# A change to a kernel

A Trainium2 kernel in raw Bass. Each change is traced through the code before it is run; then its result is given, and at the end why.

## The inputs

From the reference program:

~~~python
D_MODEL = 1024
BATCH = 1
SEQ = 512
DEPTH = 2
HEAD_DIM = 64
SSD_WIDTH = D_MODEL // 2
SSD_HEADS = SSD_WIDTH // HEAD_DIM
SSD_GROUPS = 2
SSD_STATE = 128
SSD_CONV = 4
SSD_CHUNK = 128
SSD_CONV_DIM = SSD_WIDTH + 2 * SSD_GROUPS * SSD_STATE
SB_WIDTH = D_MODEL // 4
SB_HEADS = SB_WIDTH // HEAD_DIM
SB_BLOCK = 128
NSA_WIDTH = D_MODEL // 4
NSA_HEADS = NSA_WIDTH // HEAD_DIM
CMP_LEN = 32
CMP_STRIDE = 16
SEL_BLOCK = 64
SEL_TOPK = 16
WINDOW = 512
NSA_QBLOCK = 128
FORCE_SCORE = 1e9
MIX_WIDTH = SSD_WIDTH + SB_WIDTH + NSA_WIDTH
ROT_DIM = HEAD_DIM // 4
ROPE_THETA = 500000.0
PEER_HEADS = 8
N_KEYS = 128
N_EXPERTS = N_KEYS * N_KEYS
PEER_TOPK = 16
PEER_QDIM = 256
PEER_TOKEN_BLOCK = 128
NORM_EPS = 1e-6
IN_SIZES = (SSD_WIDTH, SSD_CONV_DIM, SSD_HEADS, 3 * SB_WIDTH, NSA_WIDTH, 6 * HEAD_DIM, 3 * NSA_HEADS)
IN_DIM = sum(IN_SIZES)
IN_SPLITS = tuple(sum(IN_SIZES[:i + 1]) for i in range(len(IN_SIZES) - 1))
kernel_name = "hybrid_ssd_stickbreak_nsa_peer"
def setup_inputs(seed: int = 0) -> dict:
    key = jax.random.key(seed)
    ks = jax.random.split(key, 24)
    L, D = DEPTH, D_MODEL
    nrm = lambda k, shape, scale: jax.random.normal(k, shape, jnp.float32) * scale
    dt0 = jnp.exp(jax.random.uniform(ks[5], (L, SSD_HEADS), jnp.float32, math.log(1e-3), math.log(1e-1)))
    return {
        "x": nrm(ks[0], (BATCH, SEQ, D), 1.0),
        "norm1_w": 1.0 + nrm(ks[1], (L, D), 0.02),
        "w_in": nrm(ks[2], (L, D, IN_DIM), D ** -0.5),
        "conv_w": nrm(ks[3], (L, SSD_CONV, SSD_CONV_DIM), SSD_CONV ** -0.5),
        "conv_b": nrm(ks[4], (L, SSD_CONV_DIM), 0.02),
        "dt_bias": dt0 + jnp.log(-jnp.expm1(-dt0)),
        "a_log": jnp.log(jax.random.uniform(ks[6], (L, SSD_HEADS), jnp.float32, 1.0, 16.0)),
        "d_skip": 1.0 + nrm(ks[7], (L, SSD_HEADS), 0.02),
        "ssd_norm_w": 1.0 + nrm(ks[8], (L, SSD_WIDTH), 0.02),
        "sb_out_w": 1.0 + nrm(ks[9], (L, SB_WIDTH), 0.02),
        "nsa_q_norm_w": 1.0 + nrm(ks[10], (L, HEAD_DIM), 0.02),
        "nsa_k_norm_w": 1.0 + nrm(ks[11], (L, 3, HEAD_DIM), 0.02),
        "nsa_cmp_pos": nrm(ks[12], (L, 2, CMP_LEN, HEAD_DIM), 0.1),
        "nsa_cmp_w": nrm(ks[13], (L, 2, CMP_LEN * HEAD_DIM, HEAD_DIM), (CMP_LEN * HEAD_DIM) ** -0.5),
        "nsa_out_w": 1.0 + nrm(ks[14], (L, NSA_WIDTH), 0.02),
        "w_out": nrm(ks[15], (L, MIX_WIDTH, D), MIX_WIDTH ** -0.5),
        "norm2_w": 1.0 + nrm(ks[16], (L, D), 0.02),
        "peer_w_q": nrm(ks[17], (L, D, PEER_HEADS * PEER_QDIM), D ** -0.5),
        "peer_sub_keys": nrm(ks[18], (L, 2, N_KEYS, PEER_QDIM // 2), (PEER_QDIM // 2) ** -0.5),
        "peer_u": nrm(ks[19], (L, N_EXPERTS, D), D ** -0.5),
        "peer_v": nrm(ks[20], (L, N_EXPERTS, D), (PEER_HEADS * PEER_TOPK) ** -0.5),
    }
def setup_inputs(seed=0):
    import zlib
    import numpy as np
    out = dict(_drawn_inputs(seed))
    spreads = {}
    factors = {'conv_b': 2.833,
     'd_skip': 6.479,
     'ssd_norm_w': 3.981,
     'sb_out_w': 5.266,
     'nsa_q_norm_w': 5.759,
     'nsa_k_norm_w': 6.968,
     'nsa_out_w': 5.031,
     'norm2_w': 8.0}
    for name, (base, spread) in spreads.items():
        noise = np.random.default_rng([zlib.crc32(name.encode()), seed]).standard_normal(out[name].shape)
        drawn = base * np.exp(spread * noise) if base else spread * noise
        out[name] = __import__('jax').numpy.asarray(drawn.astype(out[name].dtype))
    for name, factor in factors.items():
        out[name] = (out[name] * factor).astype(out[name].dtype)
    return out
~~~

## The kernel

This version passes the check below. Parts that the changes do not touch are left out, as marked.

~~~python
from contextlib import ExitStack
import numpy as np
import concourse.bass as bass
from concourse import mybir
DEPTH, SEQ, D, P = 2, 512, 1024, 128
BLOCKS = SEQ // P
KT = D // P
HD = 64
SSD_W, SSD_H, SSD_N, TAPS = 512, 8, 128, 4
SB_H, NSA_H = 4, 4
CMP_LEN, CMP_STRIDE, CMP_PAD = 32, 16, 32
PEER_H, TOPK, KEYS = 8, 16, 128
EXPERTS = KEYS * KEYS
SLOTS = PEER_H * TOPK
# ... lines 15 to 19 left out
VBW = 256 + 2 * HD + 12 + 8
S_XS, S_B, S_C, S_Z, S_SBQ, S_SBK, S_VB, S_NA, S_CMP, S_OUT, S_Q = 0, 2, 3, 4, 6, 7, 8, 10, 12, 13, 17
W_SLOTS = 25
W_RING = 3
PAIRS = BLOCKS // 2
STEPS = DEPTH * PAIRS
# ... lines 26 to 37 stand in the diff
    for name, piece in pieces.items():
        piece = np.asarray(piece, np.float32)
        table[name] = (at, at + piece.shape[-1])
        at += piece.shape[-1]
        parts.append(piece)
    return np.ascontiguousarray(np.concatenate(parts, -1))
def constants():
    i = np.arange(P)
    row, col = i[:, None], i[None, :]
    last = np.arange(CMP_PAD) * CMP_STRIDE + CMP_LEN - 1
    token = np.arange(SEQ).reshape(BLOCKS, P).T
    visible = np.broadcast_to(last[None, None, None, :] <= token[:, :, None, None], (P, BLOCKS, NSA_H, CMP_PAD)).reshape(P, -1)
    inv = np.float32(500000.0) ** (-np.arange(0, 16, 2, dtype=np.float32) / np.float32(16))
    angle = (np.arange(SEQ, dtype=np.float32)[:, None] * inv[None, :]).astype(np.float32)
    rope = np.concatenate([np.cos(angle), np.sin(angle)], 1).reshape(BLOCKS, P, 16)
    return packed({
# ... lines 54 to 56 left out
        "ones": np.ones((P, 1)),
        "neg_ones": -np.ones((P, 1)),
        "later": np.where(row > col, NEG, 0.0),
        "stay": row < col,
        "stay_neg": np.where(row < col, 0.0, NEG),
        "causal_neg": np.where(col <= row, 0.0, NEG),
        "iota": np.broadcast_to(i[:TOPK], (P, TOPK)),
        "cmp_neg": np.where(visible, 0.0, NEG),
        "cmp_any": token >= CMP_LEN - 1,
        "neg_half": np.full((P, 1), -0.5),
        "head_of": (row // CMP_PAD) == np.arange(NSA_H)[None, :],
# ... lines 68 to 71 left out
def parameters(a):
    out = []
    for l in range(DEPTH):
        wide = lambda v: np.broadcast_to(v.reshape(1, -1), (P, v.size))
        k = a["nsa_k_norm_w"][l]
        out.append(packed({
            "conv_w": a["conv_w"][l].reshape(TAPS, KT, P).transpose(2, 1, 0).reshape(P, -1),
            "conv_b": by_dim(a["conv_b"][l]),
            "pos": np.concatenate([a["nsa_cmp_pos"][l, 1].T, a["nsa_cmp_pos"][l, 0].T], 0),
            "keys": a["peer_sub_keys"][l].transpose(2, 0, 1).reshape(P, -1),
# ... lines 82 to 90 stand in the diff
    out = np.zeros((DEPTH, W_SLOTS, P, KT, 256), np.float32)
    for l in range(DEPTH):
        w = a["w_in"][l].reshape(KT, P, -1).transpose(1, 0, 2)
        cut = lambda lo, n: w[:, :, lo:lo + n]
        out[l, S_XS], out[l, S_XS + 1] = cut(XS0, 256), cut(XS0 + 256, 256)
        out[l, S_B], out[l, S_C] = cut(BM0, 256), cut(CM0, 256)
# ... lines 97 to 99 left out
        out[l, S_VB + 1, :, :, 0:VBW - 256] = np.concatenate([cut(VS, HD), cut(VW, HD), cut(GATE0, 12), cut(DT0, 8)], 2)
        out[l, S_NA] = np.concatenate([cut(VC, HD), cut(KC, HD), cut(KS, HD), cut(KW, HD)], 2)
        out[l, S_NA + 1] = cut(NQ0, 256)
        cw = a["nsa_cmp_w"][l].reshape(2, CMP_LEN, HD, HD).transpose(0, 2, 1, 3).reshape(2, HD, -1)
        out[l, S_CMP] = np.concatenate([cw[1], cw[0]], 0).reshape(P, KT, 256)
# ... lines 105 to 112 left out
SLOT_END += [f"q{2 * h + 1}" for h in range(PEER_H)]
def phases():
    head = [("n1a", 0, .3), ("n1b", 0, 0), ("n1c", 0, .3), ("n1t0", 1.8, 0), ("n1t1", 1.8, 0), ("n1e0", 0, 1.3), ("n1e1", 0, 1.3)]
    for j in range(18):
        head.append((f"u{j}", 3.45, 0))
        if 2 <= j < 10:
            head.append((f"cv{j - 2}", 0, 1.5))
        if 3 <= j < 11:
            head.append((f"cs{j - 3}", 0, 0))
# ... lines 122 to 124 left out
    cost = dict(u=(3, 0), sz=(1.2, 0), sr=(4, 0), so=(1.2, 0), sp=(0, 1.6), dt=(0, .6), xt=(.8, 0), np=(0, 1.8), dl=(1.8, 0), cb=(.5, 0),
                dm=(0, 1.3), nt=(.6, 0), yp=(3.5, 0), ya=(0, 1.2), ys=(0, 1.3))
    middle = [(x, *cost.get(x[0] if x[0] == "u" else x[:2], (0, 0))) for x in order.split()]
    cmp_ = [("cz", 0, 1.2)] + [(f"cm{i}", 1.7, 0) for i in range(4)]
    cmp_ += [("cr", 0, .5), ("ct", .3, 0), ("k0", 0, 1), ("k1", 0, 0), ("k2", 0, .8), ("kt", .2, 0), ("ke", 0, 0), ("cs", 1, 0), ("cx0", 0, .9),
             ("ca", 0, 0), ("cx1", 0, 1.2), ("cp", .3, 0), ("ce", 0, 0), ("oc", .9, 0), ("og", 0, .7)]
    att = [(f"t{k}", 2.5 if k < 8 else 3.5, .7) for k in range(ATT + 5)]
    att[13:13] = [("nc0", 0, 2), ("nd0", 0, 0), ("nr0", 0, 0), ("ng0", 0, 0)]
    att += [("nc1", 0, 2), ("nd1", 0, 0), ("nr1", 0, 0), ("ng1", 0, 0)]
    tail = [("mt0", 1.8, 0), ("mt1", 1.8, 0), ("me0", 0, 1.3), ("me1", 0, 1.3)]
# ... lines 135 to 147 stand in the diff
           g_sub=1, g_exp=1, gate=1, idx=1, h2=2)
def trunk(nc, x_dram, const_dram, param_dram, w_dram, u_dram, v_dram, out_dram):
    fp32, u32 = mybir.dt.float32, mybir.dt.uint32
    ALU, ACT, AX = mybir.AluOpType, mybir.ActivationFunctionType, mybir.AxisListType
    V, S, T, G = nc.vector, nc.scalar, nc.tensor, nc.gpsimd
    ctx = ExitStack()
    with ctx:
# ... lines 155 to 161 stand in the diff
        def param(name):
            lo, hi = PARAM[name]
            return params[:, lo:hi]
        ident, iota16 = const("ident"), const("iota")
        X = sb("X", [P, BLOCKS, D])
# ... lines 167 to 175 stand in the diff
        sbkT, sbv = sb("sbkT", [P, 2, SEQ]), sb("sbv", [P, BLOCKS, 256])
        nkT, vsw = sb("nkT", [P, 2, SEQ]), sb("vsw", [P, BLOCKS, P])
        kcvcT = sb("kcvcT", [P, SEQ + CMP_STRIDE])
        state, tail = sb("state", [P, SSD_W]), sb("tail", [P, KT, TAPS - 1])
        sm = {n: sb("sm_" + n, [P, c]) for n, c in dict(
            ss1=2, rs1=2, ss5=2, rs5=2, ss2=2, rs2=2, ss3=2, rs3=2, ss4=2, rs4=2, ssq=12, rsq=12, ssc=1, rsc=1,
            dtp=16, dta=16, dt=16, ea=8, dtA=16, acs=48, nacs=16, ed=48, sg=24, mx=16, nm=16, sums=16, coef=16,
            cm=8, csum=8, crec=8, gsum=16, grec=16).items()}
        si, ch = sb("si", [P, 2, 2, 2, TOPK], u32), sb("ch", [P, 2, 2, 2, TOPK], u32)
        ci = sb("ci", [P, 2, 2, TOPK], u32)
        at = [0]
        sizes = dict(xin=KT * (PAIR + TAPS - 1), xbc=2048, zs=1024, sbqT=512, nA=1024, gd=40, nqT=512, xs_tm=1024, b_tm=512, decay=1024,
                     mix=2048, stick=896 * 3, tmp_y=512)
        arena = sb("arena", [P, sum(sizes.values())])
        lo_of = {}
        for name, n in sizes.items():
            lo_of[name] = at[0]
            at[0] += n
        def part(name, n, skip=0):
            lo = lo_of[name] + skip
            assert lo + n <= at[0]
            return arena[:, lo:lo + n]
        pairs = lambda ap: ap.rearrange("p (b d) -> p b d", b=2)
        xin = part("xin", sizes["xin"]).rearrange("p (i t) -> p i t", i=KT)
        x_dt, x_dec = pairs(part("xin", 1024)), pairs(part("xin", 1024, 1024))
        xbc = part("xbc", 2048).rearrange("p (i t) -> p i t", i=KT)
        zs = pairs(part("zs", 1024))
        sbqT = part("sbqT", 512).rearrange("p (a t) -> p a t", a=2)
        nA = pairs(part("nA", 1024))
        gd = pairs(part("gd", 40))
        nqT = part("nqT", 512).rearrange("p (a t) -> p a t", a=2)
        xs_tm = pairs(part("xs_tm", 1024))
        b_tm = part("b_tm", 512).rearrange("p (b g n) -> p b g n", b=2, g=2)
        decay = part("decay", 1024)
        nsq = part("xs_tm", 768).rearrange("p (b h d) -> p b h d", b=2, h=6)
        rt = part("tmp_y", 448).rearrange("p (n b h d) -> p n b h d", n=4, b=2, h=7)
        twice = HT[:, 0:2].rearrange("p a t -> p (a t)").rearrange("p (b c d) -> p b c d", b=2, c=2)
        mix = pairs(part("mix", 2048))
        tmp_y = part("tmp_y", 512)
        plus = [part("stick", 896, 896 * n) for n in range(2)]
        wT = part("stick", 896, 1792)
        probs = [part("stick", 512, 512 * n) for n in range(2)]
        probsT = [part("stick", 512, 1024 + 512 * n) for n in range(2)]
        tmp_o, junk_o = part("stick", 512, 2048), part("tmp_y", 512)
        cmp_z = part("xbc", 1024).rearrange("p (j c) -> p j c", j=CMP_LEN)
        rep, v_bd = part("xbc", 256, 1024), part("xbc", 256, 1280)
        kn, kbd, k2, kn2 = (part("xbc", n, 1536 + o) for n, o in ((HD, 0), (HD, 64), (128, 128), (HD, 256)))
# ... lines 223 to 236 left out
        acc = ctx.enter_context(nc.psum_tensor("acc", [P, D], fp32))
# ... lines 238 to 240 left out
        def sig(name):
            if name not in sems:
                sems[name] = ctx.enter_context(nc.semaphore(name))
            return sems[name]
# ... lines 245 to 266 left out
        def made(ins, name):
            given[name] = given.get(name, 0) + 1
            return ins.then_inc(sig(name), 1)
        def nth(n, name, k):
            return n * PER[name] + k
        class InOrder:
# ... lines 273 to 278 left out
            def upto(self, n):
                self.eng.wait_ge(self.sem, n)
            def __call__(self, ins):
                self.upto(self.put(ins))
        class Phases:
            def __init__(self, tracks):
                self.tracks = [[t, next(t)] for t in tracks]
                self.done = 0
            def upto(self, last):
                while self.done <= last:
                    for track in self.tracks:
                        while track[1] == PHASES[self.done][0]:
                            track[1] = next(track[0], None)
                    self.done += 1
                if last == len(PHASES) - 1:
                    assert all(at is None for _, at in self.tracks), self.tracks
        def over(scalars, n):
            return scalars.unsqueeze(len(scalars.shape)).to_broadcast([*scalars.shape, n])
        blk = [slice(b * P, (b + 1) * P) for b in range(BLOCKS)]
        quarter = [slice(b * 256, (b + 1) * 256) for b in range(4)]
        def groups(p):
            out = []
            for lo in range(0, 2 * p + 2, 2):
                out.append([(lo, 0, PAIR), (lo + 1, PAIR, PAIR if lo < 2 * p else P)])
            return out
# ... lines 304 to 319 stand in the diff
            def cols(i):
                return w_ring[:, (n * W_SLOTS + i) % W_RING].rearrange("p (k n) -> p k n", k=KT)
            def wait_slot(i):
                at_n = n * W_SLOTS + i
                pe.wait_ge(sig(f"w_in{at_n % W_RING}"), 16 * (at_n // W_RING + 1))
            def turned(name, b, src, diagonals, done):
                for half in range(2):
                    out = take(pe, f"{n}.{name}{b}{half}", done + str(b))
                    for i in range(4):
# ... lines 329 to 332 left out
                        last = T.matmul(out[:, blk[i]], src[:, k * P:(k + 1) * P], dg[:, at_d + b], start=True, stop=True)
# ... lines 334 to 348 left out
            def head():
                for b in range(2):
# ... lines 351 to 354 left out
                    turned("h", b, X[:, 2 * p + b], lambda k: ("diag1", 0), "n1e")
                for j, (what, *at_u) in enumerate(UNITS):
# ... lines 357 to 363 left out
                    elif what == "sv":
                        tokens(f"sv{at_u[0]}", at_u[0], UNIT_SLOT[j], f"u{j + 1}")
                    elif what == "kv":
# ... lines 367 to 439 left out
            def stick_r():
                last_kb = 2 * p + 1
                wide = lambda kb: P if kb == last_kb else PAIR
# ... lines 443 to 490 left out
            def compressed():
                weights = w_ring[:, (n * W_SLOTS + S_CMP) % W_RING].rearrange("p (j e) -> p j e", j=CMP_LEN)
                for i in range(4):
# ... lines 494 to 497 left out
                    name, lo = (("ck", HD), ("cv", 0))[i // 2]
# ... lines 499 to 539 left out
            def attention():
                for k in range(ATT + 5):
# ... lines 542 to 559 left out
                    if 0 <= k - 5 < ATT:
                        j = k - 5
                        b, i = divmod(j, 2 * NSA_H)
                        if i == 0:
                            out_a = take(pe, f"{n}.at{b}", f"nc{b}", BANKS - 1)
                        wait_freed(pe, f"{n}.p{j}")
                        lo = HD * (i // NSA_H)
                        for kb in range(2 * p + b + 1):
                            last = T.matmul(out_a[:, i * HD:(i + 1) * HD], probsT[j % 2][:, blk[kb]], vsw[:, kb, lo:lo + HD],
                                            start=(kb == 0), stop=(kb == 2 * p + b))
                        made(last, "att_o")
            def out_():
# ... lines 572 to 574 left out
                for j in range(8):
                    yield f"o{j}"
                    q, b = divmod(j, 2)
# ... lines 578 to 581 left out
                for b in range(2):
                    yield f"n2t{b}"
                    turned("n", b, X[:, 2 * p + b], lambda k: ("diag5", 0), "n2e")
                for k in range(2 * PEER_H + 2):
# ... lines 586 to 590 left out
                    if k < 2 * PEER_H:
                        features("q", k, S_Q + k // 2, f"r{k + 1}")
                    if k >= 2:
# ... lines 594 to 596 left out
                        for b in range(2):
                            last = T.matmul(out[:, blk[b]], qT[m % 2][:, blk[b]], param("keys")[:, m % 2 * P:(m % 2 + 1) * P],
# ... lines 599 to 601 left out
        def tensor_program(pe):
            run = Phases(tensor_tracks(pe, 0))
            run.upto(len(PHASES) - 1)
            for s in range(GATHERS + LAG):
                n = s // PER_STEP + 1
                if s % PER_STEP == 0 and n < STEPS:
# ... lines 608 to 614 stand in the diff
                    pe.wait_ge(sig("diag"), i + 1)
                    pe.wait_ge(sig(f"v_in{t % V_RING}"), 16 * (t // V_RING + 1))
# ... lines 617 to 623 stand in the diff
        def scalar_tracks(act, n, chain):
            l, p = divmod(n, PAIRS)
            here = slice(p * PAIR, (p + 1) * PAIR)
            def copy(dst, src, **k):
                return S.activation(dst, src, ACT.Copy, **k)
            def squares(dst, src, name, b):
                return S.activation(dst, src, ACT.Square, accum_out=sm["ss" + name][:, b:b + 1])
            def diagonal(name, b, at_d):
                made(copy(dg[:, at_d + b], ident, scale=sm["rs" + name][:, b:b + 1]), "diag" + name)
            def head():
# ... lines 634 to 637 left out
                elif l:
                    act.wait_ge(sig("x_done"), 2 * (n - 1))
                else:
                    act.wait_ge(sig("x_in1"), 16)
                squares(mix[:, 0], X[:, 2 * p], "1", 0)
                made(squares(mix[:, 1], X[:, 2 * p + 1], "1", 1), "sq1")
# ... lines 644 to 647 left out
                for j, (what, *at_u) in enumerate(UNITS):
                    yield f"u{j + 1}"
                    if what == "f":
# ... lines 651 to 655 left out
                        elif m < 10:
                            freed(copy(sbqT[:, m - 8], bank[:, 0:PAIR], scale=SCALE), name)
                        else:
                            freed(copy(sbkT[:, m - 10, here], bank[:, 0:PAIR]), name)
                    elif what == "z":
# ... lines 661 to 664 left out
                    elif what == "sv":
# ... lines 666 to 668 left out
                    elif what == "kv":
# ... lines 670 to 679 left out
            def conv():
                for i in range(KT):
                    yield f"cs{i}"
                    if i == 0 and n == 0:
                        act.wait_ge(sig("params_in"), 16)
# ... lines 685 to 814 left out
            def out_():
                yield "n2a"
                for b in range(2):
                    for q in range(4):
                        wait_freed(act, f"{n}.o{q}{b}")
                    ins = squares(mix[:, b], X[:, 2 * p + b], "5", b)
                made(ins, "sq5")
                yield "n2c"
                act.wait_ge(sig("rs5"), nth(n, "rs5", 1))
                for b in range(2):
                    diagonal("5", b, 0)
                for k in range(1, 2 * PEER_H + 3):
                    yield f"r{k}"
                    if k - 1 < 2 * PEER_H:
# ... lines 829 to 843 left out
        def scalar_program(act):
            chain = InOrder(act, "scalar_chain")
            run = Phases(scalar_tracks(act, 0, chain))
            run.upto(len(PHASES) - 1)
            for s in range(GATHERS + LAG):
                n = s // PER_STEP + 1
                if s % PER_STEP == 0 and n < STEPS:
                    run = Phases(scalar_tracks(act, n, chain))
                if s % TOPK == 0 and 0 < s <= GATHERS:
                    act.wait_ge(sig("u_used"), s)
                    b, at_s = divmod(s - TOPK, SLOTS)
# ... lines 855 to 862 stand in the diff
                        act.wait_ge(sig("v_used"), i - DIAG_RING + 1)
                    b, at_t = divmod(t, SLOTS)
                    made(S.activation(diag[:, i % DIAG_RING], ident, ACT.Copy, scale=wgt[:, b % 2, at_t:at_t + 1]), "diag")
                if n < STEPS:
                    run.upto(phase_after(n, s))
        def vector_tracks(dve, n, chain):
            l, p = divmod(n, PAIRS)
            def tt(out, in0, in1, op=ALU.mult):
                return V.tensor_tensor(out, in0, in1, op)
            def evacuate(name, b, weight):
                for half in range(2):
                    bank = wait_full(dve, f"{n}.{name}{b}{half}")
                    freed(tt(HT[:, 4 * half:4 * half + 4, blk[b]], bank[:].rearrange("p (k t) -> p k t", k=4),
                             over(param(weight)[:, 4 * half:4 * half + 4], P)), f"{n}.{name}{b}{half}")
            def head():
                for b in range(2):
                    yield f"n1e{b}"
                    if b == 0:
                        dve.wait_ge(sig("params_in"), 16 * (l + 1))
                    evacuate("h", b, "n1w")
            def conv():
                for i in range(KT):
                    yield f"cv{i}"
                    tap = lambda t: param("conv_w")[:, i * TAPS + t:i * TAPS + t + 1]
# ... lines 887 to 889 left out
                    chain(V.tensor_scalar(xbc[:, i], xin[:, i, 0:PAIR], tap(0), None, ALU.mult))
                    for t in range(1, TAPS):
                        ins = V.scalar_tensor_tensor(xbc[:, i], xin[:, i, t:t + PAIR], tap(t), xbc[:, i], ALU.mult, ALU.add)
# ... lines 893 to 898 left out
            def ssd():
# ... lines 900 to 903 left out
                made(tt(by_b("dtp"), gd[:, :, 12:20], param("dtb").unsqueeze(1).to_broadcast([P, 2, SSD_H]), ALU.add), "dtp")
                yield "dt2"
                dve.wait_ge(sig("dt_log"), nth(n, "dt_log", 1))
                chain(V.scalar_tensor_tensor(sm["dt"][:], sm["dtp"][:], 0.0, sm["dta"][:], ALU.max, ALU.add))
                made(V.scalar_tensor_tensor(by_b("dtA"), by_b("dt"), -1.0, sm["ea"][:].unsqueeze(1).to_broadcast([P, 2, SSD_H]),
                                            ALU.mult, ALU.mult), "dtA")
# ... lines 910 to 918 left out
                for b in range(2):
# ... lines 920 to 929 left out
                    if p or b:
                        bank = wait_full(dve, f"{n}.yo{b}")
                        dve.wait_ge(sig("ed"), nth(n, "ed", 1))
                        chain(tt(y, y, wait_full(dve, f"{n}.yd{b}")[:], ALU.add))
# ... lines 934 to 936 left out
                    else:
                        freed(tt(y, wait_full(dve, f"{n}.yd{b}")[:], y, ALU.add), f"{n}.yd{b}")
# ... lines 939 to 994 left out
            def compressed():
# ... lines 996 to 1031 left out
                chain(V.tensor_reduce(sm["csum"][:], pc[:, :, 0:CMP_PAD - 1], AX.X, ALU.add))
# ... lines 1033 to 1042 left out
            def attention():
                for k in range(1, ATT + 1):
# ... lines 1045 to 1048 left out
                    chain(V.reduce_max(sm["mx"][:, j:j + 1], bank[:, 0:width], AX.X))
                    made(V.tensor_scalar(sm["nm"][:, j:j + 1], sm["mx"][:, j:j + 1], -1.0, None, ALU.mult), "row_max")
            def attended():
                for b in range(2):
# ... lines 1053 to 1059 left out
                    name = f"{n}.at{b}"
# ... lines 1061 to 1063 left out
                    chain(tt(tmp_o[:, 0:256], tmp_o[:, 0:256], nsa_o[:, b], ALU.add))
                    made(tt(mix[:, b, SSD_W + 256:], tmp_o[:, 0:256], tmp_o[:, 256:512], ALU.add), "nsa_y")
            def out_():
# ... lines 1067 to 1069 left out
                for j in range(8):
                    yield f"o{j + 1}"
                    q, b = divmod(j, 2)
                    bank = wait_full(dve, f"{n}.o{q}{b}")
                    xq = X[:, 2 * p + b, quarter[q]]
                    freed(tt(xq, bank[:, 0:256], xq, ALU.add), f"{n}.o{q}{b}")
                for b in range(2):
# ... lines 1077 to 1083 stand in the diff
                    picks[i] += 1
                def last(i):
                    dve.wait_ge(sig(f"pick{i}"), picks[i])
                def other(count):
                    for _ in range(count):
                        if others:
                            others.pop(0)()
                for i, (src, work, values, indices) in enumerate(rows):
                    step(i, V.max(values[:, 0:8], src))
                other(2)
# ... lines 1094 to 1108 stand in the diff
                other(len(others))
                for i in range(len(rows)):
                    last(i)
            def decoded(h, b):
                at_n = h % 2
                e = [eq[half].rearrange("p (s k) -> p s k", k=TOPK) for half in range(2)]
                marks = {}
                def same(half):
                    marks[half] = chain.put(tt(e[half], over(chf[:, at_n, half, b], TOPK),
                                               iota16.unsqueeze(1).to_broadcast([P, TOPK, TOPK]), ALU.is_equal))
                def chosen(half):
                    chain.upto(marks[half])
                    marks[half] = chain.put(tt(e[half], e[half], sif[:, at_n, half, b].unsqueeze(1).to_broadcast([P, TOPK, TOPK])))
                def fold(half):
                    chain.upto(marks[half])
                    marks[half] = chain.put(V.tensor_reduce(picked[:, half, b, h * TOPK:(h + 1) * TOPK], e[half], AX.X, ALU.add))
                return [lambda: same(0), lambda: same(1), lambda: chosen(0), lambda: chosen(1), lambda: fold(0), lambda: fold(1)]
            def route():
                for k in range(4, 23):
                    yield f"r{k}"
                    rows = []
                    m, c = k - 4, k - 6
                    if m < 2 * PEER_H:
                        h, half = divmod(m, 2)
                        wait_freed(dve, f"{n}.sc{m}")
                        for b in range(2):
                            rows.append((sc_s[m % 2][:, b], sc_w[:, b], sv[:, h % 2, half, b], si[:, h % 2, half, b]))
                    if 0 <= c < 2 * PEER_H:
                        h, b = divmod(c, 2)
# ... lines 1138 to 1144 stand in the diff
                        dve.wait_ge(sig("top"), nth(n, "top", m + 1))
                    if 0 <= c < 2 * PEER_H:
                        h, b = divmod(c, 2)
                        V.tensor_scalar(ch[:, h % 2, 0, b], ci[:, h % 2, b], 4, None, ALU.logical_shift_right)
                        chain(V.tensor_scalar(ch[:, h % 2, 1, b], ci[:, h % 2, b], TOPK - 1, None, ALU.bitwise_and))
                        chain(V.tensor_copy(chf[:, h % 2, :, b], ch[:, h % 2, :, b]))
                yield "g0"
                g3 = g[:, n % 2].rearrange("p (b h k) -> p b h k", b=2, h=PEER_H)
                chain.upto(chain.n)
                made(tt(g3, cv, cv[:, :, :, 0:1].to_broadcast([P, 2, PEER_H, TOPK]), ALU.subtract), "g_sub")
                chain(V.scalar_tensor_tensor(picked[:, 1], picked[:, 0], float(KEYS), picked[:, 1], ALU.mult, ALU.add))
                made(V.tensor_scalar(idx[:, n % 2], picked[:, 1].rearrange("p b s -> p (b s)"), float(l * EXPERTS), None, ALU.add), "idx")
# ... lines 1157 to 1159 left out
                chain(V.tensor_reduce(gsum, g3, AX.X, ALU.add))
                chain(V.reciprocal(sm["grec"][:], sm["gsum"][:]))
                made(tt(g3, g3, over(sm["grec"][:].rearrange("p (b h) -> p b h", b=2), TOPK)), "gate")
            return [head(), conv(), ssd(), stick(), keys(), compressed(), attention(), attended(), out_(), route()]
        vector_picks = [0] * 3
        def vector_program(dve):
            chain = InOrder(dve, "vector_chain")
            run = Phases(vector_tracks(dve, 0, chain))
            run.upto(len(PHASES) - 1)
            for s in range(GATHERS + LAG):
                n = s // PER_STEP + 1
# ... lines 1171 to 1192 stand in the diff
                    b, at_s = divmod(head * TOPK, SLOTS)
                    dve.wait_ge(sig("gelu"), head + 1)
                    at_g = b % 2 * SLOTS + at_s
                    made(V.tensor_tensor(wgt[:, b % 2, at_s:at_s + TOPK], gel[:, b % 2, at_s:at_s + TOPK],
# ... lines 1197 to 1217 stand in the diff
            l, p = divmod(n, PAIRS)
            heads = lambda t: t.rearrange("p (h d) -> p h d", d=HD)
            def rstd(name, width, at_c=slice(None)):
                out = sm["rs" + name][:, at_c]
                chain(G.tensor_scalar(out, sm["ss" + name][:, at_c], 1.0 / width, EPS, ALU.mult, ALU.add))
                made(G.tensor_tensor(out, out, const("neg_half").to_broadcast([P, out.shape[1]]), ALU.pow), "rs" + name)
            def all_():
# ... lines 1225 to 1229 left out
                rstd("1", D)
                if p:
                    made(G.tensor_copy(xin[:, :, 0:TAPS - 1], tail[:]), "carry")
                else:
                    made(G.memset(xin[:, :, 0:TAPS - 1], 0.0), "carry")
                if p == 0:
                    yield "xt0"
                    wait_freed(pool, f"{n}.f7")
                    chain(G.tensor_copy(tail[:], xin[:, :, PAIR:PAIR + TAPS - 1]))
                for b in range(2):
                    yield f"xp{b}"
                    if b == 0:
                        pool.wait_ge(sig("conv"), nth(n, "conv", 8))
                        pool.wait_ge(sig("params_in"), 16 * (l + 1))
                        pool.wait_ge(sig("ed"), nth(n, "ed", 1))
                    wait_freed(pool, f"{n}.xt{b}")
                    made(G.tensor_tensor(heads(x_dt[:, b]), heads(xs_tm[:, b]), over(sm["dt"][:, 8 * b:8 * b + 8], HD), ALU.mult), "x_dt")
                    made(G.tensor_tensor(heads(mix[:, b, 0:SSD_W]), heads(xs_tm[:, b]), over(param("dskip"), HD), ALU.mult), "xskip")
                    pool.wait_ge(sig("x_dt"), nth(n, "x_dt", b + 1))
                    made(G.tensor_tensor(heads(x_dec[:, b]), heads(x_dt[:, b]), over(sm["ed"][:, 32 + 8 * b:40 + 8 * b], HD), ALU.mult), "x_dec")
# ... lines 1250 to 1261 left out
            def attended():
# ... lines 1263 to 1268 left out
                rstd("5", D)
            return [all_(), norms(), attended()]
        def pool_program(pool):
            chain = InOrder(pool, "pool_chain")
            run = Phases(pool_tracks(pool, 0, chain))
            run.upto(len(PHASES) - 1)
            for s in range(GATHERS + LAG):
                n = s // PER_STEP + 1
                if s % PER_STEP == 0 and n < STEPS:
                    run = Phases(pool_tracks(pool, n, chain))
                if s < GATHERS:
                    if s % PER_STEP == 0:
                        pool.wait_ge(sig("idx"), n)
                    if s >= U_RING:
                        pool.wait_ge(sig("u_used"), s - U_RING + 1)
                    at_s = s % PER_STEP
                    pool.indirect_dma_start(
                        out=u_rows[:, s % U_RING, :], out_offset=None, in_=u_dram,
                        in_offset=bass.IndirectOffsetOnAxis(ap=idx[:, (n - 1) % 2, at_s:at_s + 1], axis=0),
                    ).then_inc(sig(f"u_in{s % U_RING}"), 16)
                t = s - LAG
# ... lines 1290 to 1296 stand in the diff
                    at_t = t % PER_STEP
                    pool.indirect_dma_start(
                        out=v_rows[:, t % V_RING, :], out_offset=None, in_=v_dram,
# ... lines 1300 to 1306 stand in the diff
            sy.dma_start(consts[:], const_dram).then_inc(sig("consts_in"), 16)
            for n in range(STEPS):
# ... lines 1309 to 1323 stand in the diff
                sy.wait_ge(sig("x_done"), BLOCKS * (DEPTH - 1) + b + 1)
                sy.dma_start(ob[:, b:b + 1], X[:, b:b + 1]).then_inc(sig(f"out{b}"), 16)
            for b in range(BLOCKS):
                sy.wait_ge(sig(f"out{b}"), 16)
        with nc.Block() as block:
            @block.tensor
            def _(pe):
                tensor_program(pe)
            @block.scalar
            def _(act):
                scalar_program(act)
            @block.vector
            def _(dve):
                vector_program(dve)
            @block.gpsimd
            def _(pool):
                pool_program(pool)
            @block.sync
            def _(sy):
                sync_program(sy)
        for name, count in PER.items():
            assert given.get(name) == STEPS * count, (name, given.get(name), count)
def kernel(**inputs):
    import concourse.bacc as bacc
    from concourse.bass_utils import run_bass_kernel_spmd as run
    a = {name: np.ascontiguousarray(v) for name, v in inputs.items()}
    arrays = {"in_x": a["x"], "constants": constants(), "parameters": parameters(a), "weights": weight_slots(a),
              "expert_u": a["peer_u"].reshape(DEPTH * EXPERTS, D), "expert_v": a["peer_v"].reshape(DEPTH * EXPERTS, D)}
    nc = bacc.Bacc("TRN2", target_bir_lowering=False, num_devices=1)
    drams = [nc.dram_tensor(name, t.shape, mybir.dt.float32, kind="ExternalInput").ap() for name, t in arrays.items()]
    out = nc.dram_tensor("out", (1, SEQ, D), mybir.dt.float32, kind="ExternalOutput").ap()
    trunk(nc, *drams, out)
    r = run(nc, [arrays], core_ids=[0])
    return r.results[0]["out"]
~~~

## The check

Each version is built for the chip and then run in the instruction-level simulator with its race detector on. The run must end, and the outputs must be finite and agree with the reference within bounds. A version can fail by a data race, a semaphore race, a deadlock, NaN or inf, wrong values, a read of memory that it has not written, or a refusal by the build. The simulator fills memory that was never written with NaN and refuses most reads of bytes that still belong to an earlier tile.

## Change 1, to the kernel above

~~~diff
--- before.py
+++ after.py
@@ -26,12 +26,17 @@
 PAIR = 2 * P
 PER_STEP = 2 * SLOTS
 GATHERS = STEPS * PER_STEP
-U_RING, V_RING, DIAG_RING = 5, 5, 3
-LAG = TOPK + 2
-V_SHARE = 4
-BY_VECTOR = [s % V_SHARE == V_SHARE - 1 for s in range(SLOTS)]
-FIRST_VECTOR = BY_VECTOR.index(True)
-LAST_TENSOR = max(s for s in range(SLOTS) if not BY_VECTOR[s])
+U_RING, V_RING, DIAG_RING = 6, 6, 5
+LAG = TOPK + 4
+DIAG_LEAD, POOL_LAG = 2, 4
+TRUNK_AT, ROUTE_AT, DONE_AT = LAG + 2, 146, PER_STEP - 3
+def of_vector(t):
+    step, slot = divmod(t, PER_STEP)
+    if step == STEPS - 1:
+        return t % 4 == 3
+    return t % 2 == 1 if TRUNK_AT <= slot + LAG < ROUTE_AT else t % 16 == 15
+BY_VECTOR = [of_vector(t) for t in range(GATHERS)]
+VECTOR_SUMS = [0, *(int(n) for n in np.cumsum(BY_VECTOR))]
 CONST, PARAM = {}, {}
 def packed(pieces, table):
     at, parts = 0, []
@@ -82,9 +87,9 @@
             "n1w": by_dim(a["norm1_w"][l]),
             "catw": by_dim(np.concatenate([a["ssd_norm_w"][l], a["sb_out_w"][l], a["nsa_out_w"][l]])),
             "n2w": by_dim(a["norm2_w"][l]),
-            "n2w_wide": wide(a["norm2_w"][l]),
             "dtb": wide(a["dt_bias"][l]), "alog": wide(a["a_log"][l]), "dskip": wide(a["d_skip"][l]),
             "qkw": wide(np.concatenate([k[0], k[1], k[2]] + [a["nsa_q_norm_w"][l]] * NSA_H)),
+            "n2w_wide": wide(a["norm2_w"][l]),
         }, PARAM))
     return np.stack(out)
 def weight_slots(a):
@@ -135,13 +140,22 @@
     for j in range(9):
         tail += [(f"o{j}", 3.45 * (j < 8), .4 * (j > 0))]
     tail += [("n2a", 0, 0), ("n2b", 0, 0), ("n2c", 0, 0), ("n2t0", 1.8, 0), ("n2t1", 1.8, 0), ("n2e0", 0, 1.3), ("n2e1", 0, 1.3)]
-    tail += [(f"r{k}", 3.9 if k < 16 else .3, 5.6 if k >= 4 else 0) for k in range(23)]
+    for k in range(23):
+        tail.append((f"r{k}", 3.9 if k < 16 else .3, 1.9 if k >= 4 else 0))
+        if k >= 4:
+            tail += [(f"r{k}b", 0, 2.2), (f"r{k}c", 0, 2.6)]
     tail += [("g0", 0, .4), ("g1", 0, 0), ("g2", 0, 1.2)]
     return head + middle + cmp_ + att + tail
 PHASES = phases()
 ORDER = {name: i for i, (name, *_) in enumerate(PHASES)}
 assert len(ORDER) == len(PHASES)
-WORK = np.cumsum([max(work) + .5 for _, *work in PHASES])
+def slots():
+    work = np.array([max(cost) + .5 for _, *cost in PHASES])
+    at, out = ORDER["r0"], []
+    for part, lo, hi in ((work[:at], TRUNK_AT, ROUTE_AT), (work[at:], ROUTE_AT, DONE_AT)):
+        out += list(lo + (np.cumsum(part) - part) / part.sum() * (hi - lo))
+    return np.array(out)
+SLOT_OF = slots()
 PER = dict(sq1=1, rs1=1, diag1=2, carry=1, conv=8, xbc=8, dtp=1, dt_log=1, dtA=1, acs=1, ed=1, sb_ln=4, softplus=4, x_dt=2, x_dec=2,
            xskip=2, y=2, sq2=1, sq3=1, rs2=1, rs3=1, diag2=2, diag3=2, sqq=1, rsq=1, sqc=1, rsc=1, roped=1, sgate=1, cmp_z=1, k2=1,
            cmp_e=1, cmp_p=1, row_max=16, att_o=16, nsa_y=2, sq4=2, rs4=2, diag4=2, sq5=1, rs5=1, diag5=2, top=16,
@@ -155,7 +169,8 @@
         def sb(name, shape, dt=fp32):
             return ctx.enter_context(nc.sbuf_tensor(name, shape, dt))
         consts = sb("consts", [P, max(hi for _, hi in CONST.values())])
-        params = sb("params", [P, max(hi for _, hi in PARAM.values())])
+        few = PARAM["n2w_wide"][0]
+        params, n2w_wide = sb("params", [P, few]), sb("n2w_wide", [P, D])
         def const(name):
             lo, hi = CONST[name]
             return consts[:, lo:hi]
@@ -167,9 +182,9 @@
         w_ring = sb("w_ring", [P, W_RING, KT * 256])
         HT = sb("HT", [P, KT, PAIR])
         dg = sb("dg", [P, 8, P])
-        h2 = sb("h2", [P, 2, D])
+        h2 = sb("h2", [P, D])
         u_rows, v_rows = sb("u_rows", [P, U_RING, D]), sb("v_rows", [P, V_RING, D])
-        diag, acc_v = sb("diag", [P, DIAG_RING, P]), sb("acc_v", [P, D])
+        diag = sb("diag", [P, DIAG_RING, P])
         dots, gel, wgt = (sb(n, [P, 2, SLOTS]) for n in ("dots", "gel", "wgt"))
         idx = sb("idx", [P, 2, PER_STEP], u32)
         g = sb("g", [P, 2, PER_STEP])
@@ -304,16 +319,9 @@
         def col_of(kb):
             return kb // 2 * 512 + kb % 2 * PAIR
         def before(v):
-            whole, rest = divmod(v, SLOTS)
-            vector = whole * sum(BY_VECTOR) + sum(BY_VECTOR[:rest])
-            return v - vector, vector
+            return v - VECTOR_SUMS[v], VECTOR_SUMS[v]
         def phase_after(n, slot):
-            lo, hi = (n - 1) * PER_STEP + LAG + 2, n * PER_STEP - 3
-            if slot < lo:
-                return -1
-            if slot >= hi:
-                return len(PHASES) - 1
-            return int((WORK <= WORK[-1] * (slot - lo + 1) / (hi - lo)).sum()) - 1
+            return int((SLOT_OF <= slot - (n - 1) * PER_STEP).sum()) - 1
         def tensor_tracks(pe, n):
             l, p = divmod(n, PAIRS)
             here = [blk[2 * p + b] for b in range(2)]
@@ -608,7 +616,7 @@
                     run = Phases(tensor_tracks(pe, n))
                 t = s - LAG
                 at_t = t % SLOTS
-                if t >= 0 and not BY_VECTOR[at_t]:
+                if t >= 0 and not BY_VECTOR[t]:
                     i = before(t)[0]
                     if at_t == 0 and t:
                         pe.wait_ge(sig("x_done"), t // SLOTS)
@@ -617,7 +625,7 @@
                     for half in range(2):
                         at_h = slice(half * 512, (half + 1) * 512)
                         last = T.matmul(acc[:, at_h], diag[:, i % DIAG_RING], v_rows[:, t % V_RING, at_h],
-                                        start=(at_t == 0), stop=(at_t == LAST_TENSOR))
+                                        start=(at_t == 0), stop=(t == max(q for q in range(t - at_t, t - at_t + SLOTS) if not BY_VECTOR[q])))
                     made(last, "v_used")
                 if n < STEPS:
                     run.upto(phase_after(n, s))
@@ -855,8 +863,8 @@
                     if s > 2 * SLOTS:
                         act.wait_ge(sig("weights"), s // TOPK - 2 * PEER_H)
                     made(S.activation(gel[:, b % 2, at_s:at_s + TOPK], dots[:, b % 2, at_s:at_s + TOPK], ACT.Gelu), "gelu")
-                t = s - LAG
-                if t >= 0 and not BY_VECTOR[t % SLOTS]:
+                t = s - LAG + DIAG_LEAD
+                if 0 <= t < GATHERS and not BY_VECTOR[t]:
                     i = before(t)[0]
                     act.wait_ge(sig("weights"), t // TOPK + 1)
                     if i >= DIAG_RING:
@@ -1077,7 +1085,7 @@
                     yield f"n2e{b}"
                     evacuate("n", b, "n2w")
             picks = vector_picks
-            def top16(rows, others=()):
+            def top16(rows, others):
                 others = list(others)
                 def step(i, ins):
                     made(ins, f"pick{i}")
@@ -1094,15 +1102,16 @@
                 for i, (src, work, values, indices) in enumerate(rows):
                     last(i)
                     step(i, V.max_index(indices[:, 0:8], values[:, 0:8], src))
+                yield
+                for i, (src, work, values, indices) in enumerate(rows):
+                    last(i)
+                    step(i, V.match_replace(work, values[:, 0:8], src, -3.0e38))
                 other(1)
                 for i, (src, work, values, indices) in enumerate(rows):
                     last(i)
-                    step(i, V.match_replace(work, values[:, 0:8], src, -3.0e38))
-                other(2)
-                for i, (src, work, values, indices) in enumerate(rows):
-                    last(i)
                     step(i, V.max(values[:, 8:16], work))
-                other(2)
+                other(1)
+                yield
                 for i, (src, work, values, indices) in enumerate(rows):
                     last(i)
                     step(i, V.max_index(indices[:, 8:16], values[:, 8:16], work))
@@ -1138,7 +1147,12 @@
                         chain(tt(cand.rearrange("p (i j) -> p i j", i=TOPK), over(sv[:, h % 2, 0, b], TOPK),
                                  sv[:, h % 2, 1, b].unsqueeze(1).to_broadcast([P, TOPK, TOPK]), ALU.add))
                         rows.append((cand, cand_w, cv[:, b, h], ci[:, h % 2, b]))
-                    top16(rows, decoded(*divmod(c - 1, 2)) if 0 <= c - 1 < 2 * PEER_H else ())
+                    parts = top16(rows, decoded(*divmod(c - 1, 2)) if 0 <= c - 1 < 2 * PEER_H else ())
+                    next(parts)
+                    yield f"r{k}b"
+                    next(parts)
+                    yield f"r{k}c"
+                    next(parts, None)
                     if m < 2 * PEER_H:
                         h, half = divmod(m, 2)
                         made(V.tensor_copy(sif[:, h % 2, half], si[:, h % 2, half]), "top")
@@ -1171,22 +1185,22 @@
                 if s % PER_STEP == 0 and n < STEPS:
                     run = Phases(vector_tracks(dve, n, chain))
                 if s < GATHERS:
-                    if s % PER_STEP == 0:
+                    b, at_s = divmod(s, SLOTS)
+                    if at_s == 0:
                         m = n - 1
                         dve.wait_ge(sig("rs5"), nth(m, "rs5", 1))
                         dve.wait_ge(sig("gate"), nth(m, "gate", 1))
+                        dve.wait_ge(sig("n2w_in"), 16 * (m // PAIRS + 1))
                         if s:
                             dve.wait_ge(sig("u_used"), s)
-                        for b in range(2):
-                            made(V.scalar_tensor_tensor(h2[:, b], X[:, m % PAIRS * 2 + b], sm["rs5"][:, b:b + 1], param("n2w_wide"),
-                                                        ALU.mult, ALU.mult), "h2")
-                        dve.wait_ge(sig("h2"), nth(m, "h2", 2))
-                    b, at_s = divmod(s, SLOTS)
+                        made(V.scalar_tensor_tensor(h2[:], X[:, b % BLOCKS], sm["rs5"][:, b % 2:b % 2 + 1], n2w_wide[:],
+                                                    ALU.mult, ALU.mult), "h2")
+                        dve.wait_ge(sig("h2"), b + 1)
                     dve.wait_ge(sig(f"u_in{s % U_RING}"), 16 * (s // U_RING + 1))
                     if at_s == 0 and b >= 2:
                         dve.wait_ge(sig("gelu"), (b - 1) * PEER_H)
                     rows_u = u_rows[:, s % U_RING, :]
-                    made(V.tensor_tensor_reduce(out=rows_u, in0=rows_u, in1=h2[:, b % 2], scale=1.0, scalar=0.0, op0=ALU.mult,
+                    made(V.tensor_tensor_reduce(out=rows_u, in0=rows_u, in1=h2[:], scale=1.0, scalar=0.0, op0=ALU.mult,
                                                 op1=ALU.add, accum_out=dots[:, b % 2, at_s:at_s + 1]), "u_used")
                 if s % TOPK == 1 and TOPK < s < GATHERS + TOPK:
                     head = s // TOPK - 1
@@ -1197,21 +1211,18 @@
                                          g[:, b // 2 % 2, at_g:at_g + TOPK], ALU.mult), "weights")
                 t = s - LAG
                 b, at_t = divmod(t, SLOTS)
-                if t >= 0 and BY_VECTOR[at_t]:
+                Xb = X[:, b % BLOCKS]
+                if t >= 0 and BY_VECTOR[t]:
                     dve.wait_ge(sig(f"v_in{t % V_RING}"), 16 * (t // V_RING + 1))
                     dve.wait_ge(sig("weights"), t // TOPK + 1)
-                    i = before(t)[1]
-                    first = at_t == FIRST_VECTOR
-                    if not first:
-                        dve.wait_ge(sig("v_used_vector"), i)
-                    elif b:
-                        dve.wait_ge(sig("x_done"), b)
-                    made(V.scalar_tensor_tensor(acc_v[:], v_rows[:, t % V_RING, :], wgt[:, b % 2, at_t:at_t + 1],
-                                                X[:, b % BLOCKS] if first else acc_v[:], ALU.mult, ALU.add), "v_used_vector")
+                    if before(t)[1]:
+                        dve.wait_ge(sig("v_used_vector"), before(t)[1])
+                    made(V.scalar_tensor_tensor(Xb, v_rows[:, t % V_RING, :], wgt[:, b % 2, at_t:at_t + 1], Xb, ALU.mult, ALU.add),
+                         "v_used_vector")
                 if t >= 0 and at_t == SLOTS - 1:
                     dve.wait_ge(sig("v_used"), before(t + 1)[0])
                     dve.wait_ge(sig("v_used_vector"), before(t + 1)[1])
-                    made(V.tensor_tensor(X[:, b % BLOCKS], acc[:], acc_v[:], ALU.add), "x_done")
+                    made(V.tensor_tensor(Xb, acc[:], Xb, ALU.add), "x_done")
                 if n < STEPS:
                     run.upto(phase_after(n, s))
         def pool_tracks(pool, n, chain):
@@ -1290,7 +1301,7 @@
                 if t >= 0:
                     if t >= V_RING:
                         old = t - V_RING
-                        if BY_VECTOR[old % SLOTS]:
+                        if BY_VECTOR[old]:
                             pool.wait_ge(sig("v_used_vector"), before(old)[1] + 1)
                         else:
                             pool.wait_ge(sig("v_used"), before(old)[0] + 1)
@@ -1300,7 +1311,7 @@
                         in_offset=bass.IndirectOffsetOnAxis(ap=idx[:, t // PER_STEP % 2, at_t:at_t + 1], axis=0),
                     ).then_inc(sig(f"v_in{t % V_RING}"), 16)
                 if n < STEPS:
-                    run.upto(phase_after(n, s))
+                    run.upto(phase_after(n, s - POOL_LAG) if s % PER_STEP < PER_STEP - 1 else len(PHASES) - 1)
         def sync_program(sy):
             xb = x_dram.rearrange("o (b p) d -> (o p) b d", p=P)
             sy.dma_start(X[:, 0:2], xb[:, 0:2]).then_inc(sig("x_in0"), 16)
@@ -1309,15 +1320,19 @@
                 for i in range(W_SLOTS):
                     at_n = n * W_SLOTS + i
                     if n and i == 0 and n % PAIRS == 0:
-                        sy.wait_ge(sig("h2"), nth(n, "h2", 0))
-                        sy.dma_start(params[:], param_dram[n // PAIRS]).then_inc(sig("params_in"), 16)
+                        sy.wait_ge(sig("gate"), nth(n, "gate", 0))
+                        sy.dma_start(params[:], param_dram[n // PAIRS, :, 0:few]).then_inc(sig("params_in"), 16)
+                    if n and i == 22 and n % PAIRS == 0:
+                        sy.wait_ge(sig("h2"), 2 * n)
+                        sy.dma_start(n2w_wide[:], param_dram[n // PAIRS, :, few:]).then_inc(sig("n2w_in"), 16)
                     if n == 0 and i == 1:
-                        sy.dma_start(params[:], param_dram[0]).then_inc(sig("params_in"), 16)
+                        sy.dma_start(params[:], param_dram[0, :, 0:few]).then_inc(sig("params_in"), 16)
                     if at_n >= W_RING:
                         m, j = divmod(at_n - W_RING, W_SLOTS)
                         wait_full(sy, f"{m}.{SLOT_END[j]}")
                     sy.dma_start(w_ring[:, at_n % W_RING], w_dram[n // PAIRS, i]).then_inc(sig(f"w_in{at_n % W_RING}"), 16)
                     if n == 0 and i == 8:
+                        sy.dma_start(n2w_wide[:], param_dram[0, :, few:]).then_inc(sig("n2w_in"), 16)
                         sy.dma_start(X[:, 2:4], xb[:, 2:4]).then_inc(sig("x_in1"), 16)
             ob = out_dram.rearrange("o (b p) d -> (o p) b d", p=P)
             for b in range(BLOCKS):
~~~

### Trace

1. Hunks in order.
- Constants: `U_RING, V_RING` 6, `DIAG_RING` 5, `LAG` 20; `BY_VECTOR` indexed by global t; `TRUNK_AT` 22, `ROUTE_AT` 146, `DONE_AT` 253.
- `n2w_wide` moves last in the pack and gets its own buffer and semaphore `n2w_in`.
- Phases `r{k}b`, `r{k}c`; `SLOT_OF` and `phase_after` replace `WORK`.
- `h2` shrinks to [P, D]; `acc_v` is removed; the rings grow.
- Tensor: new `stop` index. Scalar: `diag` is written `DIAG_LEAD` slots early.
- `top16` becomes a generator.
- Vector: `h2` is made per block; v rows accumulate in place in `X`.
- Pool: phases lag by `POOL_LAG`.
- Sync: `params` reload waits on `gate`; `n2w_wide` loads at i=8 (n=0) and i=22 (n=2).

2. Numbers. SLOTS 128, PER_STEP 256, STEPS 4, GATHERS 1024. The trunk of step n runs in slots 22 to 253 of gather step n-1. `r0` starts at exactly slot 146, and every earlier phase starts in 22 to 145. The last `SLOT_OF` lies below 253, so all phases are issued by slot 253.

3. `BY_VECTOR` at block starts: t = 0, 128, ... is even and not 3 mod 4, so the tensor engine owns at_t 0 and `start=True` is always issued. For steps 0 to 2, slot 127 has 147 ≥ 146 and 127 % 16 == 15, so it is a vector slot. The `stop` slot is 126. The final add waits on `before(t + 1)` of both counters, and `VECTOR_SUMS` has 1025 entries for v=1024.

4. SBUF growth per partition: rings +8 KiB, `diag` +1 KiB, `h2` -4 KiB, `acc_v` -4 KiB, `params` split 0. Net +1 KiB; the total cannot be formed from the printed lines.

5. `h2` counts. One per block gives 8, equal to STEPS × `h2=2`. The wait `b + 1` follows the write for block b. The overwrite is guarded by `u_used >= s`, covering every earlier reduce that read `h2`.

6. Is `X[:, b % BLOCKS]` unmodified when `h2` reads it? For b=1 at s=128, in-place adds to block 1 start at t=143, s=163. Block 0's first add is t=3 (slot 1 has 21 < 22 and 1 % 16 ≠ 15). It waits on `weights >= 1`, which follows `gelu`, `u_used` and the `h2` wait. The read precedes the write through semaphores.

7. In-place chain. Each add waits `v_used_vector >= before(t)[1]`, so it follows the previous add. The first add to a block follows the trunk's residual adds through `sq5`, `rs5` and the vector wait on `rs5`. The removed `x_done` wait guarded `acc_v`, which is gone. The trunk of step n touches the other pair: `2 * p + b` with p = n % 2, against gather blocks of step n-1. Step n-2's last add falls at s = 255+20, slot 19, before slot 22.

8. `sm["rs5"]`. Is it overwritten before the moved read? The old code read both columns at `s % PER_STEP == 0`. Column 1 is now read at slot 128 of gather step m, while the trunk of step m+1 runs. That trunk's Pool track ends with `rstd("5", D)`, whose first line `G.tensor_scalar(out, sm["ss" + name]...)` writes both columns of `rs5`.

9. Where does that write fall? It belongs to phase `n2b`, just before `r0`. The work from `n2b` to `r0` is .5 + .5 + 2.3×2 + 1.8×2 = 9.2. The pre-route total includes 18 × 3.95 for the head units, about 75 for attention, about 35 for `o{j}`, plus the conv, middle and compressed phases, so well above 250. The span is 124 slots, so 9.2 units take under 5 slots: `n2b` starts near slot 142, and Pool issues it near 146. That is after slot 128 in issue, so the question is whether semaphores order it.

10. Pool at slot s waits `u_used >= s - 5`. By slot 134 it has waited for `u_used >= base + 129`, the reduce of slot 128, which the vector engine issued behind `wait_ge(h2, b + 1)`. The `h2` read of column 1 is therefore complete before Pool passes slot 134, and the `rs5` write at about 146 is ordered after it. The suspicion closes. For m=3 no later trunk exists.

11. `n2w_wide` reload for n=2 waits `h2 >= 4`, made at s=384, slot 128 of gather step 1. It sits before `w_ring` slot 22, a query slot (S_Q 17 + 5, used at `r10`, after slot 146). Can the vector engine reach slot 128 without weight slot 22? Phases up to 128 need only slots below 17, which sync issues earlier. No cycle. The reader at s=512 waits `n2w_in >= 32` (m=2); m=0,1 wait 16. The second DMA cannot be in flight with the first, since `h2` needs the first.

12. `params` reload waits `gate >= nth(2, "gate", 0)` = 2. `gate` ends step 1's route. Its readers in step 1 precede it: tensor `keys` matmuls through `sc` and `top`, vector `n2w` evacuation through the features it feeds, Pool and scalar parameters through the mix. Layer 1 readers wait `params_in >= 32` in the printed vector and Pool lines. The scalar `conv` wait is printed only for n == 0; its later guard is in omitted lines.

13. Scalar `diag` lead. At s, t = s-18 needs `weights >= t // 16 + 1`. Head 0: t=0 at s=18; `weights` 1 is made by vector at s=17 after `gelu` 1 from scalar s=16. The ring wait `v_used >= i - 4` needs tensor slot t_old+20. The tensor engine reaches it at or before slot s-3, since t_old ≤ t-5. The tensor consumer at s+2 waits `diag >= i + 1`. Bound `t < GATHERS` stops the overrun at s=1042, 1043.

14. Rings with LAG 20: Pool issues v gather t at slot t+20, waiting for use of t-6 at slot t+14. `idx[(n)%2]` is rewritten at `g0` near slot 251, long after the v gathers of step n-2 were consumed by slot 19. `wgt[b % 2]` is rewritten for block b+2 at slot 17 of that block: head 0 columns only, whose readers ran in block b's slots 18 to 35.

15. Can `POOL_LAG` deadlock? Another engine at slot s may wait on a Pool phase issued at Pool slot s+4. Pool's slot s+4 needs `u_used >= s - 1`, and v use of t = s+4-20-6, which is engine slot s-2. Vector has done those before its phases at s. A tensor engine stalled in slot s has issued v use through s. A tensor engine stalled on a Pool phase at slot s' ≤ s needs only vector slots below s', and those rely on earlier phases. Scalar at slot s has written diagonals to s+2. Pool finishes all phases at slot 255 before waiting on `idx`. Each of Pool's ring waits at slot s+4 points to an engine slot before s.

16. `top16` generator. Three `next` calls match two yields. `decoded` has six steps: `other(2)`, 1, 1, then the remaining two, in order, `chosen` and `fold` each with `chain.upto`. Between parts only gather instructions intervene, touching `u_rows`, `v_rows`, `dots`, `gel`, `g`, `wgt`, `X`, `acc`, `h2`. Each `max_index` and `match_replace` takes its values as an operand, and each `last(i)` wait stays. Only route yields the new names, in `PHASES` order for k = 4 to 22.

17. Weighing. No printed line yields a certain fault. The riskiest new access is the slot-128 read of `sm["rs5"]` column 1 against the next trunk's Pool write, closed by `pool.wait_ge(sig("u_used"), s - U_RING + 1)`. Remaining risk lies in SBUF space, in a wait cycle through omitted phases under the lag, and in unguarded layer-1 `params` reads. The forecast is a pass.

Verdict before the run: it passes the check (chance of passing: 66 in 100).

### Result

The version passed the check. It also gave the right result on a Trainium2 chip.

## Why change 1 passed

A near version deadlocked:

~~~text
DeadlockException: Deadlock detected!
simulate(): machine quiescent with 6 timeline(s) still parked — deadlock:
  Core 0: DVE waits for SP, SP waits for DVE.
  Core 0: DVE is stuck at I-14724 (EventSemaphore, just before kernel.py:878): params_in (Sem143) is 16 and must be >= 32. SP I-27944 (DMACopy, kernel.py:1322) would add 16, but SP is stuck at it.
  Core 0: SP is stuck at I-27944 (DMACopy, kernel.py:1322): h2 (Sem183) is 3 and must be >= 4. DVE I-15434 (TensorScalarPtr, kernel.py:1194) would add 1, but comes 475 instructions after I-14724, where DVE is stuck; 4 more instructions would add to it.
[cut]
~~~

From that version to this one (the hunks that bear on the fault; 2 others are left out):

~~~diff
--- before.py
+++ after.py
@@ -170,5 +170,6 @@
             return ctx.enter_context(nc.sbuf_tensor(name, shape, dt))
         consts = sb("consts", [P, max(hi for _, hi in CONST.values())])
-        params = sb("params", [P, max(hi for _, hi in PARAM.values())])
+        few = PARAM["n2w_wide"][0]
+        params, n2w_wide = sb("params", [P, few]), sb("n2w_wide", [P, D])
         def const(name):
             lo, hi = CONST[name]
@@ -1190,7 +1191,8 @@
                         dve.wait_ge(sig("rs5"), nth(m, "rs5", 1))
                         dve.wait_ge(sig("gate"), nth(m, "gate", 1))
+                        dve.wait_ge(sig("n2w_in"), 16 * (m // PAIRS + 1))
                         if s:
                             dve.wait_ge(sig("u_used"), s)
-                        made(V.scalar_tensor_tensor(h2[:], X[:, b % BLOCKS], sm["rs5"][:, b % 2:b % 2 + 1], param("n2w_wide"),
+                        made(V.scalar_tensor_tensor(h2[:], X[:, b % BLOCKS], sm["rs5"][:, b % 2:b % 2 + 1], n2w_wide[:],
                                                     ALU.mult, ALU.mult), "h2")
                         dve.wait_ge(sig("h2"), b + 1)
@@ -1319,8 +1321,11 @@
                     at_n = n * W_SLOTS + i
                     if n and i == 0 and n % PAIRS == 0:
+                        sy.wait_ge(sig("gate"), nth(n, "gate", 0))
+                        sy.dma_start(params[:], param_dram[n // PAIRS, :, 0:few]).then_inc(sig("params_in"), 16)
+                    if n and i == 22 and n % PAIRS == 0:
                         sy.wait_ge(sig("h2"), 2 * n)
-                        sy.dma_start(params[:], param_dram[n // PAIRS]).then_inc(sig("params_in"), 16)
+                        sy.dma_start(n2w_wide[:], param_dram[n // PAIRS, :, few:]).then_inc(sig("n2w_in"), 16)
                     if n == 0 and i == 1:
-                        sy.dma_start(params[:], param_dram[0]).then_inc(sig("params_in"), 16)
+                        sy.dma_start(params[:], param_dram[0, :, 0:few]).then_inc(sig("params_in"), 16)
                     if at_n >= W_RING:
                         m, j = divmod(at_n - W_RING, W_SLOTS)
~~~

The weak place is the layer-1 reload of `params`. `h2` is now made once per block (`if at_s == 0`), so the fourth `h2` falls at s=384, slot 128 of gather step 1. Step 2's trunk starts at slot 22 of that step, and its vector `head` begins with `dve.wait_ge(sig("params_in"), 16 * (l + 1))`, which is 32.

The near version kept `n2w_wide` inside `params`, so the reload stood behind `sy.wait_ge(sig("h2"), 2 * n)`. The message shows the cycle: DVE parked at I-14724, that wait (line 878 there counts out to the `V.tensor_tensor` line of `tt`, which `evacuate` issues next), with `params_in` at 16; SP parked at I-27944 with `h2` at 3 (s=0, 128, 256); the fourth, I-15434, lies 475 instructions later on DVE's own queue. The rule comes from the code and the message: a wait cannot depend on an increment that its own engine issues later. The original kernel also waited for `h2` 4, but made the third and fourth at s=256, ahead of the trunk.

This version gives `n2w_wide` its own buffer. `params` reloads on `sy.wait_ge(sig("gate"), nth(n, "gate", 0))`, value 2, made at the end of gather step 0. Only the `n2w_wide` load waits for `h2` 4, at `i == 22`; that weight slot serves `r10`, after slot 146, so DVE passes slot 128 without it. Its reader waits on `n2w_in`. The chip run gave the right result.

The trace in hindsight. Steps 11 and 12 decided it, though step 17 ranked the `rs5` read as riskiest; the near version broke at the `params` reload.

Two slips, neither affecting the outcome. Step 2, "every earlier phase starts in 22 to 145": `n2e1` has `SLOT_OF` above 145 (1.8 of more than 261 units over 124 slots), so it is issued at 146. Step 9, "about 35 for `o{j}`": 8 × 3.95 + 0.9 = 32.5.

Step 9 placed `rstd("5", D)` in `n2b` on left-out lines; steps 12 and 15 also leaned on unprinted phases. The pass settles SBUF space and the lag cycle, and the race detector flagged no `params` read.

To carry over. When a read of a once-per-layer buffer moves later in an engine's program, recompute the slot at which the reload's guard count is reached. Check that this engine has no earlier wait on that reload, nor on any DMA issued behind it on the same queue.
